# A change to a kernel

A Trainium2 kernel in Tile. Each change is traced through the code before it is run; then its result is given, and at the end why.

## The inputs

From the reference program:

~~~python
D_MODEL = 2048
BATCH = 1
SEQ = 1024
DEPTH = 1
DEC_BATCH = 8
DEC_SEQ = 1
PAST_LEN = 4096
PAGE_SIZE = 128
ATT_HEADS = 8
ATT_KV_HEADS = 2
ATT_HEAD_DIM = 128
ATT_WIDTH = ATT_HEADS * ATT_HEAD_DIM
ATT_KV_WIDTH = ATT_KV_HEADS * ATT_HEAD_DIM
ATT_SCALE = ATT_HEAD_DIM ** -0.5
IDX_HEADS = 16
IDX_DIM = 64
IDX_SCALE = (IDX_HEADS * IDX_DIM) ** -0.5
TOPK_MAX = 256
Q_BLOCK = 128
ML_HEADS = 4
ML_QK_DIM = 128
ML_V_DIM = 256
ML_WIDTH = ML_HEADS * ML_V_DIM
ML_CHUNK = 64
MIX_WIDTH = ATT_WIDTH + ML_WIDTH
RMS_EPS = 1e-6
IN_SIZES = (ATT_WIDTH, ATT_KV_WIDTH, ATT_KV_WIDTH, IDX_HEADS * IDX_DIM, IDX_DIM, IDX_HEADS, ATT_WIDTH,
            ML_HEADS * ML_QK_DIM, ML_HEADS * ML_QK_DIM, ML_WIDTH, ML_HEADS, ML_HEADS, ML_WIDTH, ML_WIDTH)
IN_WIDTH = sum(IN_SIZES)
kernel_name = "hymba_dsa_mlstm_decoder_step"
_drawn_inputs = setup_inputs
def setup_inputs(seed: int = 0) -> dict:
    key = jax.random.key(seed)
    ks = jax.random.split(key, 20)
    n_pages = PAST_LEN // PAGE_SIZE
    used = DEC_BATCH * n_pages
    n_pool = used + max(1, used // 4)
    f32 = jnp.float32
    page_table = jax.random.permutation(ks[0], n_pool)[:used].reshape(DEC_BATCH, n_pages).astype(jnp.int32)
    return {
        'x_prompt': jax.random.normal(ks[1], (BATCH, SEQ, D_MODEL), f32),
        'x_sample': jax.random.normal(ks[2], (DEC_BATCH, DEC_SEQ, D_MODEL), f32),
        'cache_k': jax.random.normal(ks[3], (DEPTH, n_pool, PAGE_SIZE, ATT_KV_HEADS, ATT_HEAD_DIM), f32),
        'cache_v': jax.random.normal(ks[4], (DEPTH, n_pool, PAGE_SIZE, ATT_KV_HEADS, ATT_HEAD_DIM), f32),
        'cache_idx_k': jax.random.normal(ks[5], (DEPTH, n_pool, PAGE_SIZE, IDX_DIM), f32),
        'state_C': 0.1 * jax.random.normal(ks[6], (DEPTH, DEC_BATCH, ML_HEADS, ML_V_DIM, ML_QK_DIM), f32),
        'state_n': 0.5 * jax.random.normal(ks[7], (DEPTH, DEC_BATCH, ML_HEADS, ML_QK_DIM), f32),
        'state_m': jax.random.normal(ks[8], (DEPTH, DEC_BATCH, ML_HEADS), f32),
        'page_table': page_table,
        'norm_w': 1.0 + 0.01 * jax.random.normal(ks[9], (DEPTH, D_MODEL), f32),
        'w_in': jax.random.normal(ks[10], (DEPTH, D_MODEL, IN_WIDTH), f32) * D_MODEL ** -0.5,
        'b_igate': 0.1 * jax.random.normal(ks[11], (DEPTH, ML_HEADS), f32),
        'b_fgate': 3.0 + 0.1 * jax.random.normal(ks[12], (DEPTH, ML_HEADS), f32),
        'ml_norm_w': 1.0 + 0.01 * jax.random.normal(ks[13], (DEPTH, ML_WIDTH), f32),
        'w_out': jax.random.normal(ks[14], (DEPTH, MIX_WIDTH, D_MODEL), f32) * MIX_WIDTH ** -0.5,
        'final_norm_w': 1.0 + 0.01 * jax.random.normal(ks[15], (D_MODEL,), f32),
    }
def setup_inputs(seed=0):
    import zlib
    import numpy as np
    out = dict(_drawn_inputs(seed))
    spreads = {}
    factors = {'norm_w': 3.364,
     'ml_norm_w': 200.0,
     'final_norm_w': 161.337,
     'b_igate': 2.965,
     'cache_k': 3.484,
     'cache_v': 3.563,
     'cache_idx_k': 3.615}
    for name, (base, spread) in spreads.items():
        noise = np.random.default_rng([zlib.crc32(name.encode()), seed]).standard_normal(out[name].shape)
        drawn = base * np.exp(spread * noise) if base else spread * noise
        out[name] = __import__('jax').numpy.asarray(drawn.astype(out[name].dtype))
    for name, factor in factors.items():
        out[name] = (out[name] * factor).astype(out[name].dtype)
    return out
~~~

## The kernel

This version passes the check below. Parts that the changes do not touch are left out, as marked.

~~~python
from contextlib import ExitStack
import numpy as np
import concourse.bass as bass
import concourse.tile as tile
from concourse import bacc, mybir
F32 = mybir.dt.float32
F32R = mybir.dt.float32r
BF16 = mybir.dt.bfloat16
I32 = mybir.dt.int32
AF = mybir.ActivationFunctionType
OP = mybir.AluOpType
AX = mybir.AxisListType
PSUM = bass.MemoryType.PSUM
D = 2048
S = 1024
NB = 8
R = S + NB
# ... lines 18 to 31 left out
MK_SCALE = 128 ** -0.5
NEG = -1e30
POS = 1e30
T_MISC = 0
T_IQ = 1
T_AK = 9
T_AV = 11
T_AQ = 13
T_MQ = 21
T_MK = 25
T_MV = 29
T_G = 37
T_AZ = 53
NT = 61
T_PRE = 58
T_SC = 7
MIXED = {4: ((1, 2, 3), (0,)), 5: ((3, 2), (0, 1)), 6: ((3,), (0, 1, 2))}
PAIRS = 12
K_KEPT = 8
T_S = T_G
HN = 388
PN = 256
C_ID = 0
C_I16 = 128
C_P64 = 144
C_PIX = 145
NCST = 146
C_MCM = 146
C_TRI = 274
C_CAUS = 402
C_I256 = 530
C_G8 = 786
# ... lines 64 to 88 left out
class Job:
    def __init__(self, name, start, end, weight, gen, *conds):
        self.name, self.start, self.end, self.weight, self.gen, self.conds = name, start, end, weight, gen, conds
class Lane:
    def __init__(self, jobs):
        self.jobs = list(jobs)
        self.cur = None
        self.debt = 0.0
        self.done = set()
        self.now = 0
    def _next(self):
        if self.cur is None:
            self.job = self.jobs.pop(0)
            self.left = self.job.weight
            self.cur = self.job.gen()
        try:
            w = next(self.cur)
        except StopIteration:
            self.done.add(self.job.name)
            self.cur = None
            return 0.0
        quarters = max(1.0, self.job.end * 4 - self.now)
# ... lines 111 to 113 left out
    def _ready(self):
        return bool(self.jobs) and self.jobs[0].start * 4 <= self.now and all(f() for f in self.jobs[0].conds)
    def step(self, now):
        self.now = now
        self.debt -= 1.0
        while self.debt < 0:
            if self.cur is None and not self._ready():
# ... lines 121 to 123 left out
    def ensure(self, name):
        while name not in self.done:
            assert self.cur is not None or self.jobs, name
            self._next()
def body(tc, A, stop=None):
    nc = tc.nc
    V, SC, G, PE, SY = nc.vector, nc.scalar, nc.gpsimd, nc.tensor, nc.sync
    ctx = ExitStack()
    fix = ctx.enter_context(tc.tile_pool(name="fix", bufs=1))
    psj = ctx.enter_context(tc.tile_pool(name="psj", bufs=1, space=PSUM))
    psg = ctx.enter_context(tc.tile_pool(name="psg", bufs=5, space=PSUM))
    wst = ctx.enter_context(tc.tile_pool(name="wst", bufs=3))
    cst = fix.tile([128, NCST], F32, name="cst")
    ident = cst[:, C_ID:C_ID + 128]
    nw = fix.tile([128, 16 + 8 + 16], F32, name="nw")
    mlw = nw[:, 16:24]
    fnw = nw[:, 24:40]
    cmask = fix.tile([128, 256], BF16, name="cmask")
    V.memset(cmask, 0.0)
    def spin(n):
        p = psg.tile([128, 512], F32, name="bank")
        for _ in range(n):
# ... lines 146 to 149 left out
    ear = early.enter_context(tc.tile_pool(name="ear", bufs=1, side="right"))
# ... lines 151 to 161 left out
    rstd = fix.tile([128, R], F32, name="rstd")
# ... lines 163 to 183 left out
    def wload(src, cols, pool, raws, bufs, tag=""):
# ... lines 185 to 194 left out
    def wsplit(src, cols, pool, raws, bufs, tie=False, tag=""):
# ... lines 196 to 215 left out
    def row_rstd(accs, out, n, pool, tie=False):
# ... lines 217 to 232 left out
        G.tensor_tensor(r[:, :m], r[:, :m], mhalf.to_broadcast([128, m]), OP.pow)
# ... lines 234 to 248 left out
    def xsplit(k, xr, c0, cn):
        h = xv(k, 0, c0, cn)
        xs = xr[:, c0:c0 + cn]
        a = SC.activation(h, xs, AF.Copy, scale=nw[:, k:k + 1])
        return a, V.scalar_tensor_tensor(xv(k, 1, c0, cn), xs, nw[:, k:k + 1], h.bitcast(F32), OP.mult, OP.subtract)
    def xbegin():
# ... lines 255 to 259 left out
        pin(SY.dma_start(nw, A["nw"]))
        for _, _, load, _ in ws:
# ... lines 262 to 265 left out
        for _, _, load, _ in ws:
# ... lines 267 to 299 left out
    def chunks(t):
        return CHQ if T_IQ <= t < T_AK else CH
    def evac(t, ps, cols, pool=None):
        full = pool.tile([128, R], F32, name="mfull") if t == T_MISC else None
        chs = chunks(t)
        for c, (c0, cn) in enumerate(chs):
            if full is not None:
                e = full[:cols, c0:c0 + cn]
            elif t < T_AK:
# ... lines 309 to 311 left out
            if t >= T_SC:
                SC.activation(e, ps[c][:cols, :cn], AF.Copy, scale=MK_SCALE if T_MK <= t < T_MV else 1.0)
            else:
                V.tensor_tensor(e, ps[c][:cols, :cn], rstd[:cols, c0:c0 + cn], OP.mult)
                if t in MIXED:
                    V.tensor_tensor(e, ps[len(chs) + c][:cols, :cn], e, OP.add)
            cp = min(cn, S - c0)
            if c + 1 == len(chs):
                G.tensor_copy(dec[:cols, t, :], e[:, cp:cn])
            if t == T_MISC:
                pass
            elif t < T_AK:
# ... lines 324 to 335 left out
            elif t < T_AV:
                j = t - T_AK
# ... lines 338 to 343 left out
            elif t < T_MQ:
                j = t - T_AQ
                SY.dma_start(aqS[j // 4][(j % 4) * 128:(j % 4 + 1) * 128, c0:c0 + cp], e[:, :cp])
            else:
                j = t - T_MQ
# ... lines 349 to 382 left out
    def job_index(groups):
        with tc.tile_pool(name="ix", bufs=2) as px:
            ki = [px.tile([128, S], F32R, name=f"ki{x}", bufs=1) for x in range(2)]
            for x in range(2):
                for z in range(2):
                    SY.dma_start(ki[x][z * 64:z * 64 + 64, :].bitcast(F32), kS[x * 64:x * 64 + 64])
            qv = qS.rearrange("(h p) r -> p h r", p=128)
            quads = [(i, h) for blocks in groups for i in blocks for h in range(0, 16, 4)]
            qis = {}
            def load_q(n):
                if n < len(quads):
                    i, h = quads[n]
                    qis[n] = px.tile([128, 4, 128], F32R, name="qi", bufs=2)
                    SY.dma_start(qis[n].bitcast(F32), qv[:, h:h + 4, i * 128:(i + 1) * 128])
            nq = 0
# ... lines 398 to 403 stand in the diff
                for q, i in enumerate(blocks):
                    W = (i + 1) * 128
                    s = px.tile([128, groups[-1][q] * 128 + 128], F32, name=f"s{q}", bufs=1)
                    Sv.append(s)
                    for h in range(16):
                        qi = qis[nq]
                        for c0, cn in cuts(W):
                            p = bank()
                            for x in range(2):
                                PE.matmul(p[:, :cn], qi[:, h % 4, :], ki[x][:, c0:c0 + cn], start=(x == 0), stop=(x == 1))
                            r = px.tile([128, 512], F32, name="rl", bufs=2)
                            SC.activation(r[:, :cn], p[:, :cn], AF.Relu)
# ... lines 416 to 422 left out
                            last = c0 + cn == W
                            nl = cn - 128 if last else cn
                            if nl:
                                V.tensor_scalar(s[:, c0:c0 + nl], r[:, :nl], wv, None, OP.mult)
                            if last:
# ... lines 428 to 446 left out
                for q, W in enumerate(Ws):
# ... lines 448 to 450 left out
                    tops.append(px.tile([128, S], BF16, name="qi" if q < 2 else "rl", bufs=2))
# ... lines 452 to 458 left out
                for bit in range(30, 15, -1):
# ... lines 460 to 463 left out
                    yield sum(Ws) * 0.9 + 1500
# ... lines 465 to 472 left out
                yield sum(Ws) + 1500
                for bit in range(15, -1, -1):
# ... lines 475 to 478 left out
                    yield sum(Ws) * 0.9 + 1500
                for q, i in enumerate(blocks):
                    W = Ws[q]
# ... lines 482 to 496 left out
    def job_att():
        early.close()
        blocks = [(0, i) for i in range(7, -1, -1)] + [(1, i) for i in range(8)]
        pairs = [(g, i, hp) for g, i in blocks for hp in range(2)]
        with tc.tile_pool(name="at", bufs=2) as pa:
            cur = {}
            def load_k(g):
# ... lines 504 to 508 left out
                cur["k"] = kH, kL
            def load_v(g):
                vt = []
                for x in range(2):
                    vt.append(pa.tile([128, 512], F32, name="pP", bufs=6))
                    SY.dma_start(vt[x], avS[g][:, x * 512:x * 512 + 512])
                return vt
            def split_v(vt):
                vH, vL = (pa.tile([128, 8, 128], F32R, name=f"v{x}", bufs=1) for x in "HL")
                for b4 in range(2):
                    p = bank().rearrange("p (a b) -> p a b", a=4)
                    for j in range(4):
                        PE.transpose(p[:, j, :], vt[b4][:, j * 128:j * 128 + 128], ident)
                    bs = slice(b4 * 4, b4 * 4 + 4)
                    SC.copy(vH[:, bs], p)
                    V.tensor_tensor(vL[:, bs], p, vH[:, bs].bitcast(F32), OP.subtract)
                cur["v"] = vH, vL
                cur["rc"] = pa.tile([128, 4, 8], F32, name="rc", bufs=2)
            def load_q(g, i):
                W = (i + 1) * 128
# ... lines 529 to 536 left out
            def split_q(q, bias):
# ... lines 538 to 540 left out
                cur["q"] = qH, q, bias
            def scores(pair, x, S2):
                g, i, hp = pair
                kH, kL = cur["k"]
                qH, qL, bias = cur["q"]
# ... lines 546 to 549 left out
                for hh in range(2):
# ... lines 551 to 558 left out
                    S2["P"][hh].append(P)
# ... lines 560 to 573 left out
            def start():
                return {"st": [pa.tile([128, 6], F32, name="st", bufs=4) for _ in range(2)], "P": [[], []]}
            def groups(pair):
# ... lines 577 to 579 left out
                n0 = sum((k2 + kn) * 128 <= cs[0][1] for k2, kn in gs)
                return gs[:n0], gs[n0:]
            def values(pair, S2, gs):
                g, i, hp = pair
                vH, vL = cur["v"]
# ... lines 585 to 592 left out
                            PE.transpose(pt[:, kk * 256 + hh * 128:kk * 256 + hh * 128 + 128],
                                         S2["P"][hh][x][:, c0 - cs[x][0]:c0 - cs[x][0] + 128], ident)
                    pH, pL = (pa.tile([128, 512], F32R, name=f"pt{x}", bufs=2) for x in "HL")
                    kw = kn * 256
                    SC.copy(pH[:, :kw], pt[:, :kw])
                    V.tensor_tensor(pL[:, :kw], pt[:, :kw], pH[:, :kw].bitcast(F32), OP.subtract)
                    for kk in range(kn):
                        ks_ = slice(kk * 256, kk * 256 + 256)
                        for z, (a_, b_) in enumerate(((vH, pH), (vH, pL), (vL, pH))):
                            PE.matmul(oT[:, :256], a_[:, k2 + kk, :], b_[:, ks_],
                                      start=(k2 + kk == 0 and z == 0), stop=(k2 + kk == i and z == 2))
            cost = [1.0 + (i + 1) * 0.5 for _, i, _ in pairs]
# ... lines 605 to 611 stand in the diff
            now = start()
            scores(pairs[0], 0, now)
            scores(pairs[0], 1, now)
            soft(pairs[0], now)
# ... lines 616 to 621 stand in the diff
                if nxt:
                    if nxt[0] != g:
                        load_k(nxt[0])
                    if nxt[2] == 0:
                        split_q(*pre)
                        if n + 3 < len(pairs):
                            pre = load_q(*blocks[(n + 1) // 2 + 1])
                    new = start()
                    scores(nxt, 0, new)
                values(pair, now, ga)
                if nxt and nxt[0] != g:
                    vt = load_v(nxt[0])
                yield cost[n]
                if nxt:
                    scores(nxt, 1, new)
                    soft(nxt, new)
                values(pair, now, gb)
                for hh in range(2):
                    V.reciprocal(cur["rc"][:, hp * 2 + hh, i:i + 1], now["st"][hh][:, 3:4])
                ob = pa.tile([128, 2, 128], F32, name="ob", bufs=1)
                SC.copy(ob, now["oT"][:, :256].rearrange("p (a b) -> p a b", a=2))
                SY.dma_start(attS[g].rearrange("(j p) r -> p j r", p=128)[:, hp * 2:hp * 2 + 2, i * 128:(i + 1) * 128],
                             ob)
                if nxt is None or nxt[0] != g:
                    p = bank()
                    PE.transpose(p[:32, :128], cur["rc"].rearrange("p h i -> p (h i)"), ident)
                    rt = pa.tile([128, 512], F32, name="pP", bufs=6)[:32, :128]
# ... lines 649 to 656 stand in the diff
    mlc = {}
    def job_gates():
        gT = fix.tile([128, 3, 32], F32, name="gT")
        mlc["gT"] = gT
        with tc.tile_pool(name="gt", bufs=1) as pg:
            ig = pg.tile([32, 128], F32, name="ig")
            fx = pg.tile([32, 128], F32, name="fx")
            bc = pg.tile([32, 2], F32, name="bc")
            SY.dma_start(bc, A["bcol"])
            for h in range(4):
                SY.dma_start(ig[h * 8:h * 8 + 8, :], miscS[80 + h, :S].rearrange("(c t) -> c t", t=128))
                SY.dma_start(fx[h * 8:h * 8 + 8, :], miscS[84 + h, :S].rearrange("(c t) -> c t", t=128))
# ... lines 669 to 719 left out
    def job_ml():
        gT = mlc["gT"]
        with tc.tile_pool(name="ml", bufs=2) as pm:
            C = pm.tile([128, 4, 258], F32, name="C", bufs=1)
            mcm = pm.tile([128, 128], F32, name="mcm", bufs=1)
            SY.dma_start(mcm, A["cst"][:, C_MCM:C_MCM + 128])
            onec = pm.tile([128, 2, 2], F32, name="onec", bufs=1)
            V.memset(onec, 0.0)
            V.memset(onec[:, :, 0:1], 1.0)
            def split(x, name):
                H, L = (pm.tile([128, 2, 128], F32R, name=name + y, bufs=1) for y in "HL")
# ... lines 731 to 733 left out
            def load(c, h0):
                qkv = pm.tile([128, 8, 128], F32, name="qkv")
                SY.dma_start(qkv, mlS[c, :, h0 // 2])
                qk, vT = qkv[:, 0:4], qkv[:, 4:8]
                rb = pm.tile([128, 2, 2, 128], F32, name="rb")
                SY.dma_start(rb.rearrange("p x h t -> p (x h t)"),
                             rowS[c, h0 // 2].rearrange("x h t -> (x h t)").partition_broadcast(128))
                return c, h0, qk, vT, rb
            def col(c, h0, x):
                return gT[:, x, h0 * 8 + c:(h0 + 1) * 8 + c + 1:8].unsqueeze(2).to_broadcast([128, 2, 128])
            def decay(c, h0, qk, vT, rb):
                dk = pm.tile([128, 2], F32, name="dk")
                pin(V.tensor_copy(dk, rb[:, 1, :, 127]))
                d = pm.tile([128, 2, 128], F32, name="d")
                pin(V.tensor_tensor(d, rb[:, 0], col(c, h0, 0), OP.subtract))
                V.tensor_tensor(d, d, mcm.unsqueeze(1).to_broadcast([128, 2, 128]), OP.max)
                SC.activation(d, d, AF.Exp, scale=-1.0)
                qt = pm.tile([128, 2, 128], F32, name="qt", bufs=2)
                V.tensor_tensor(qt, qk[:, 0:2], rb[:, 1], OP.mult)
                return c, h0, qk, vT, dk, d, qt
            def prep(c, h0, qk, vT, dk, d, qt):
# ... lines 755 to 758 left out
                    PE.transpose(pS[:, 2 + hh, :], qk[:, 2 + hh, :], ident)
                pv = bank().rearrange("p (a b) -> p a b", a=2)
                for x in range(4):
                    PE.transpose(pv[:, x // 2, (x % 2) * 128:(x % 2) * 128 + 128], vT[:, x, :], ident)
                V.tensor_tensor(d, pS[:, 0:2], d, OP.mult)
                dH, dL = split(d, "d")
                ks = pm.tile([128, 2, 128], F32, name="ks", bufs=1)
                V.tensor_tensor(ks, pS[:, 2:4], col(c, h0, 1), OP.mult)
                kH, kL = split(ks, "ks")
                aH, aL = (pm.tile([128, 2, 258], F32R, name=f"a{x}", bufs=1) for x in "HL")
                SC.copy(aH[:, :, :256], pv)
                V.tensor_tensor(aL[:, :, :256], pv, aH[:, :, :256].bitcast(F32), OP.subtract)
                G.tensor_copy(aH[:, :, 256:258], onec)
                G.tensor_scalar(aL[:, :, 256:258], onec, 0.0, None, OP.mult)
                return c, h0, dk, qt, ((dH, aH), (dH, aL), (dL, aH)), ((kH, aH), (kH, aL), (kL, aH))
            def main(c, h0, dk, qt, dv, kv):
                nds = []
                for hh in range(2):
                    h = h0 + hh
                    nd = bank()[:, :258]
                    if c:
                        PE.matmul(nd, qt[:, hh, :], C[:, h, :], start=True, stop=False)
                    for z, (l, r) in enumerate(dv):
                        PE.matmul(nd, l[:, hh, :], r[:, hh, :], start=(c == 0 and z == 0), stop=(z == 2))
                    nds.append(nd)
                    cu = bank()[:, :258]
                    for z, (l, r) in enumerate(kv):
                        PE.matmul(cu, l[:, hh, :], r[:, hh, :], start=(z == 0), stop=(z == 2))
                    if c:
                        V.scalar_tensor_tensor(C[:, h, :], C[:, h, :], dk[:, hh:hh + 1], cu, OP.mult, OP.add)
                    else:
                        V.tensor_copy(C[:, h, :], cu)
                st = pm.tile([128, 6, 2], F32, name="st", bufs=4)
                for hh in range(2):
                    h, nd = h0 + hh, nds[hh]
                    V.tensor_scalar(st[:, 0, hh:hh + 1], nd[:, 256:257], -1.0, gT[:, 2, h * 8 + c:h * 8 + c + 1],
                                    OP.mult, OP.max)
                    V.tensor_tensor(st[:, 0, hh:hh + 1], st[:, 0, hh:hh + 1], nd[:, 256:257], OP.max)
                V.reciprocal(st[:, 1], st[:, 0])
                for hh in range(2):
                    hn = pm.tile([128, 256], BF16, name="hn", bufs=1)
                    SC.activation(hn, nds[hh][:, :256], AF.Square, scale=st[:, 1, hh:hh + 1],
                                  accum_out=st[:, 2, hh:hh + 1])
                G.tensor_scalar(st[:, 3], st[:, 2], 1.0 / 256, EPS, OP.mult, OP.add)
                G.tensor_tensor(st[:, 4], st[:, 3], mhalf.to_broadcast([128, 2]), OP.pow)
# ... lines 804 to 810 stand in the diff
                tsl = slice(c * 128, (c + 1) * 128)
                pH = bank().rearrange("p (a b) -> p a b", a=4)
                for hh in range(2):
                    for x in range(2):
                        PE.transpose(pH[:, hh * 2 + x, :], hms[hh][:, x * 128:x * 128 + 128], ident)
                hT = pm.tile([128, 4, 128], F32, name="hT", bufs=1)
                SC.copy(hT, pH)
                SY.dma_start(hS.rearrange("(j p) r -> p j r", p=128)[:, 2 * h0:2 * h0 + 4, tsl], hT)
            steps = [(c, h0) for c in range(8) for h0 in (0, 2)]
            ld = [load(*steps[0]), load(*steps[1])]
            for _ in range(5):
                yield 1
            dcs = [decay(*ld.pop(0))]
            yield 1
            cur = prep(*dcs.pop())
            ld.append(load(*steps[2]))
            dcs = [decay(*ld.pop(0))]
# ... lines 828 to 836 stand in the diff
                if n + 1 < len(steps):
                    cur = prep(*dcs.pop())
                    if n + 2 < len(steps):
                        dcs = [decay(*ld.pop(0))]
                    yield 1
            tail(*mid)
            for h in range(4):
                SY.dma_start(A["C_p"][h], C[:, h, :256])
                SY.dma_start(A["n_p"][h].rearrange("(p o) -> p o", o=1), C[:, h, 256:257])
    slotS = tc.dram_tile([NB, 256], I32, name="slotS")
    krowS = dt_([NB, 1024], "krowS")
    qrowS = dt_([NB, 1024], "qrowS")
# ... lines 849 to 856 left out
    def job_dscore():
        with tc.tile_pool(name="ds", bufs=2, side="right") as pd:
# ... lines 859 to 875 left out
            def fetch(m):
                if m < NB * 4:
                    kp = pd.tile([128, 4, 128], F32, name="kp", bufs=3)
                    pin(G.indirect_dma_start(out=kp.rearrange("p r k -> p (r k)"), out_offset=None, in_=A["cik"],
                                             in_offset=bass.IndirectOffsetOnAxis(ap=idx[:, m:m + 1], axis=0)))
                    kps.append(kp)
# ... lines 882 to 909 left out
    def job_dsel():
        NP1 = NPG + 1
        with tc.tile_pool(name="dq", bufs=1, side="right") as pd:
# ... lines 913 to 1020 left out
    def job_dml():
# ... lines 1022 to 1032 left out
        if True:
# ... lines 1034 to 1042 left out
            for _ in range(4):
# ... lines 1044 to 1060 left out
            mq = dec[:, T_MQ:T_MQ + 4, :]
# ... lines 1062 to 1067 left out
            for _ in range(3):
# ... lines 1069 to 1086 left out
            if True:
# ... lines 1088 to 1094 left out
                nxt = fetch(0, 0)
                for b in range(NB):
                    for u in range(2):
                        bc, Cb = nxt
                        if b * 2 + u + 1 < NB * 2:
                            nxt = fetch(b + u, 1 - u)
# ... lines 1101 to 1121 left out
            G.tensor_tensor(t1, t1, mhalf.unsqueeze(2).to_broadcast([128, 4, NB]), OP.pow)
# ... lines 1123 to 1125 left out
    def job_datt():
        with tc.tile_pool(name="da", bufs=1, side="right") as pd:
# ... lines 1128 to 1140 left out
            pm = pd.tile([128, 2, NB * 72], F32, name="pm")
            V.memset(pm, 0.0)
            def gather(src, b):
                out = []
                for u in range(2):
                    g = pd.tile([128, 256], F32, name="kv", bufs=16)
                    gi = G.indirect_dma_start(out=g, out_offset=None, in_=A[src],
                                         in_offset=bass.IndirectOffsetOnAxis(ap=idxs[:, b, u:u + 1], axis=0))
                    out.append(g)
# ... lines 1150 to 1157 left out
            with tc.tile_pool(name="dq", bufs=1, side="right") as pq:
# ... lines 1159 to 1164 left out
            for b in range(NB):
                if b + 2 < NB:
                    kgs.append(gather("ck", b + 2))
                if b + 2 < NB:
                    qbs.append(qload(b + 2))
                qb, kg = qbs.pop(0), kgs.pop(0)
                for u in range(2):
                    jk = pd.tile([128, 8, 128], F32, name="jk", bufs=1)
                    v = V.tensor_tensor(jk.rearrange("p (v h) d -> p v h d", v=2),
                                    kg[u].rearrange("p (v d) -> p v d", v=2).unsqueeze(2).to_broadcast([128, 2, 4, 128]),
                                    qb.rearrange("p (v h) d -> p v h d", v=2), OP.mult)
                    pin(v)
                    V.tensor_reduce(lT[:, u, b * 8:b * 8 + 8], jk, AX.X, OP.add)
                V.tensor_tensor(kn[:, b, :].rearrange("p (v h) -> p v h", v=2),
                                dec[:, T_AQ:T_AQ + 8, b].rearrange("p (v h) -> p v h", v=2),
                                dec[:, T_AK:T_AK + 2, b].unsqueeze(2).to_broadcast([128, 2, 4]), OP.mult)
                yield 5000
            vgs = [gather("cv", b) for b in range(2)]
            tied.append(1)
# ... lines 1184 to 1191 stand in the diff
            pn = bank()
            PE.matmul(pn[:64, 0:1], kn.rearrange("p b h -> p (b h)"), onesf[:, 0:1], start=True, stop=True)
            st = pd.tile([64, 8], F32, name="st")
            P = pd.tile([64, 256], F32, name="P")
            V.tensor_tensor_reduce(out=P, in0=p2[:64, :256], in1=bias, scale=1.0, scalar=-3e38, op0=OP.add,
                                   op1=OP.max, accum_out=st[:, 0:1])
            V.tensor_tensor(st[:, 1:2], pn[:64, 0:1], bn, OP.add)
            V.tensor_tensor(st[:, 2:3], st[:, 0:1], st[:, 1:2], OP.max)
            V.tensor_scalar(st[:, 2:3], st[:, 2:3], -ATT_SCALE, None, OP.mult)
            SC.activation(P, P, AF.Exp, bias=st[:, 2:3], scale=ATT_SCALE, accum_out=st[:, 3:4])
            SC.activation(st[:, 4:5], st[:, 1:2], AF.Exp, bias=st[:, 2:3], scale=ATT_SCALE)
            V.tensor_tensor(st[:, 3:4], st[:, 3:4], st[:, 4:5], OP.add)
# ... lines 1204 to 1216 left out
            V.tensor_copy(pm.rearrange("p u (b w) -> p u b w", b=NB)[:, :, :, :8],
                          PT[:, 0:2].rearrange("p u (b h) -> p u b h", b=NB))
            for b in range(6, NB):
                vgs.append(gather("cv", b))
# ... lines 1221 to 1227 left out
            for n in range(2 * NB):
                b, u = n // 2, n % 2
                m = PE.matmul(po[:64, :256], pm[:, u, b * 64:b * 64 + 64], vgs[b][u], start=(n == 0), stop=(n == 2 * NB - 1))
# ... lines 1231 to 1246 left out
    def job_norm():
        with tc.tile_pool(name="nr", bufs=3, side="right") as pn:
# ... lines 1249 to 1256 left out
            nxt = [fetch(0), fetch(1)]
            yield 1
            for n in range(16):
                o, r, row = nxt.pop(0)
                pin(V.tensor_tensor(o, o, r, OP.mult))
                if n + 2 < 16:
                    nxt.append(fetch(n + 2))
                yield 1
                SY.dma_start(row, o)
    def att_free():
        return "datt" in lanes[1].done
    def ix_free():
        return "index" in lanes[0].done
    def ix_weight(blocks):
        w = sum((i + 1) * 128 for i in blocks)
# ... lines 1272 to 1283 stand in the diff
    mixb = [[None] * KT for _ in CB]
    mctx = ExitStack()
    pb0 = None
    def mixload(ci, k, pool, tie=False):
        c0, cn = CB[ci]
        h = pool.tile([128, cn], F32R, name=f"mH{k}", bufs=1)
        l = pool.tile([128, cn], F32R, name=f"mL{k}", bufs=1)
        dma = SY.dma_start(l.bitcast(F32), gateV[k, :, c0:c0 + cn])
        if tie:
            pin(dma)
        src = attS[k // 4][(k % 4) * 128:(k % 4 + 1) * 128] if k < 8 else hS[(k - 8) * 128:(k - 7) * 128]
        SY.dma_start(h.bitcast(F32), src[:, c0:c0 + cn])
# ... lines 1296 to 1325 left out
    def proj(ts, hook=None, after=None):
        pss = []
        for x, t in enumerate(ts):
            nc_ = len(chunks(t))
            if x:
                pss.append([bank() for c in range(nc_)])
            else:
                pss.append([psj.tile([128, 512], F32, name=f"pj{(t * nc_ + c) % 3}") for c in range(nc_)])
        for q in range(4):
            ws = []
            for x, t in enumerate(ts):
                cols = NMISC if t == 0 else 128
                with tc.high_priority():
# ... lines 1339 to 1342 left out
                    elif x:
                        ws.append(wsplit(wsrc(t, q), cols, x0, 2, 4, True))
                    else:
                        ws.append(wsplit(wsrc(t, q), cols, wst, 2, 3))
            if hook:
                with tc.high_priority():
                    xloads(q)
            for x, t in enumerate(ts):
                cols = NMISC if t == 0 else 128
                H, L = ws[x]
                for c in range(len(pss[x])):
                    step = lambda: next(norm, None)
                    between = {(2, 0): {0: step}, (2, 1): {0: step, 2: step}}.get((x, c)) if hook and q == 3 else None
                    mm(pss[x][c], cols, t, q, c, H, L, between or {})
            side(ts[0] * 4 + q)
# ... lines 1358 to 1370 stand in the diff
    def xhook(q, ws):
        if q:
            ws.append(wsplit(wsrc(0, q), NMISC, wst, 2, 3, True))
        else:
            ws += xbegin()
    def xloads(q):
        for k in range(max(2, q * 4), q * 4 + 4):
            xload(k)
            if k == 9:
                pin(SY.dma_start(cst, A["cst"][:, :NCST]))
                ctmp = x0.tile([128, 256], F32, name="ctmp", bufs=1)
                pin(SY.dma_start(ctmp, A["cst"][:, C_TRI:C_TRI + 256]))
                pin(V.tensor_copy(trib, ctmp[:, :128]))
                pin(V.tensor_copy(cmask[:, 128:256], ctmp[:, 128:256]))
    norm = row_rstd([acc], rstd, R, x0, True)
    pss = proj((0, 1, 2), xhook)
    with tc.high_priority():
        for _ in norm:
            pass
    x0ctx.close()
    with tc.tile_pool(name="mp", bufs=1) as mp, tc.tile_pool(name="iqp", bufs=1) as iqp, \
            tc.tile_pool(name="rp", bufs=5) as rp:
        with tc.high_priority():
            misc = evac(0, pss[0], NMISC, mp)
        with tc.high_priority():
            for t in (1, 2):
                evac(t, pss[t], 128, iqp)
        ys = {}
        def xfetch(n):
            for k in range(len(ys), min(KT, n)):
                y = ys[k] = rp.tile([128, R], F32, name="y")
# ... lines 1402 to 1408 stand in the diff
                V.tensor_tensor(xv(k, 1, c0, cn), y[:, c0:c0 + cn], h.bitcast(F32), OP.subtract)
            SY.dma_start(xS[k], y)
            xfetch(k + 6)
        plan = list(range(KT))
        slots = {(3, 0): 1, (3, 1): 1, (3, 2): 1, (3, 3): 1, (4, 0): 1, (4, 1): 1, (4, 2): 1, (4, 3): 1, (5, 1): 1,
                 (5, 2): 1, (5, 3): 1, (6, 0): 1, (6, 1): 1, (6, 2): 1, (6, 3): 1, (7, 0): 1}
        def after(t, n):
            with tc.high_priority():
                for _ in range(slots.get((t, n), 0)):
                    rescale(plan.pop(0))
        xfetch(5)
        for t in range(3, T_AK):
            if t in MIXED:
                un, sc = MIXED[t]
                ps = [psj.tile([128, 512], F32, name=f"pj{c}") for c in range(2)] + [bank() for c in range(2)]
                n = 0
                for x, qs in enumerate((un, sc)):
                    for y, q in enumerate(qs):
                        with tc.high_priority():
                            H, L = wsplit(wsrc(t, q), 128, wst, 2, 3)
                        for c in range(2):
                            mm(ps[x * 2 + c], 128, t, q, c, H, L, n0=y, n9=len(qs) - 1)
                        side(t * 4 + n)
                        after(t, n)
# ... lines 1433 to 1439 left out
    def xsums(t, q):
        k = t - T_AK - 1
# ... lines 1442 to 1444 left out
        a11, a21, a12, a22 = (evp.tile([128, CN], F32, name="ev") for _ in range(4))
# ... lines 1446 to 1455 left out
    for t in range(T_AK, T_S - 2):
# ... lines 1457 to 1473 left out
    def fill_load(name, ph):
        out = []
        for k in range(4):
# ... lines 1477 to 1481 left out
            out.append(e[:, :n])
# ... lines 1483 to 1499 left out
    def wfetch(j, v):
# ... lines 1501 to 1507 left out
        elif j == T1:
            t1s[v] = wst.tile([128, 4, 128], F32, name="wraw", bufs=2)
            SY.dma_start(t1s[v], a1)
            adds.append((t1s[v], b1))
        elif j == T3:
            SY.dma_start(slot[j], b1)
            adds.append((slot[j], b2))
    def addup():
        while adds:
            t_, w_ = adds.pop(0)
            G.dma_start(t_, w_, accum_op=OP.add)
# ... lines 1519 to 1526 left out
    def product(ws, ps, reg, first, last):
        H, L = ws
        n = PN if reg[0] == "P" else HN
        for k in range(4):
            for w_, xz, z in ((H, 0, 0), (H, 1, 1), (L, 0, 2)):
                PE.matmul(ps[:, :n], w_[:, k, :], REG[reg][k](xz), start=(first and k == 0 and z == 0),
                          stop=(last and k == 3 and z == 2), skip_group_check=True)
    keep = {}
    parts, free, just = {}, [], []
    ahead = [(v, x, c) for v, (_, n) in enumerate(seq) if any(m == n for _, m in seq[:v])
             for x, c in ((0, 1), (0, 0), (1, 1), (1, 2), (1, 0), (0, 2))]
    def second(v):
        return any(m == seq[v][1] for _, m in seq[:v])
# ... lines 1540 to 1552 left out
    def out(v, x, c, ps, sv=None, eng=SC):
# ... lines 1554 to 1583 left out
        later.append(lambda: (use(n, x, c, e), just.append(e)))
    def fifth(v, ps):
# ... lines 1586 to 1591 left out
        for c in (1, 2):
# ... lines 1593 to 1597 left out
            out_.append(e)
# ... lines 1599 to 1602 left out
    def use(n, x, c, e):
# ... lines 1604 to 1606 left out
        if t < T_G:
            if cp < cn:
                G.tensor_copy(dec[:, t, :], e[:, cp:cn])
            j = t - T_MQ
# ... lines 1611 to 1623 left out
        elif t < T_AZ:
# ... lines 1625 to 1629 left out
            if (n, c) in keep:
# ... lines 1631 to 1634 left out
                G.dma_start(gateS[(8 + gi) * 128:(9 + gi) * 128, c0:c0 + cn], h[:, :cn])
            else:
                keep[n, c] = h
        else:
# ... lines 1639 to 1642 left out
            G.dma_start(gateS[j * 128:(j + 1) * 128, c0:c0 + cn], h[:, :cn])
    def seed(v, dst, src):
        if second(v):
            e, ring = parts.pop((v, 0, 1))
            V.tensor_tensor(dst[:, :HN], src[:, :HN], e[:, :HN], OP.add)
            if ring:
                just.append(e)
        else:
            seed2(dst, src)
    def seed2(dst, src):
        if "index" in lanes[0].done:
# ... lines 1654 to 1660 left out
    for q2 in ((2, 3), (0, 1)):
        for x, t in enumerate((t0, t1)):
            for q in q2:
# ... lines 1664 to 1667 left out
                side(t0 * 4 + st)
# ... lines 1669 to 1694 left out
    now = T_S * 4
# ... lines 1696 to 1702 left out
    for v, (ph, n) in enumerate(seq):
        A_, B_, C_ = pj[v % 2], pj[1 - v % 2], pj[2]
        t = T_S + v
        if t == T_AZ + 4:
            lanes[0].ensure("att")
        if t == T_PRE:
            lanes[0].ensure("ml")
            lanes[1].ensure("norm")
            pb0 = mctx.enter_context(tc.tile_pool(name="pb0", bufs=1, side="right"))
            pend += PRE
        move = v + 1 < len(seq) and seq[v + 1][0] != ph
        if move:
            if t >= T_G:
                lanes[1].ensure("dml")
# ... lines 1717 to 1724 left out
        with hi():
            w1 = split(B21, v)
            if move:
# ... lines 1728 to 1735 left out
        product(w1, B_, "A12", False, True)
        with hi():
            addup()
            out(v, 0, 0, C_)
            w1 = split(T1, v)
            if v + 1 == len(seq):
                for q in range(2):
                    ready.append(wst.tile([128, 4, 128], F32, name="wraw", bufs=2))
                    SY.dma_start(ready[q], A["wo"][0, q])
            if move:
                f2 = fill_load("A12", nx)
                fill(f1)
# ... lines 1748 to 1754 stand in the diff
            seed2(B_, A_)
            w2 = split(B22, v)
            if move:
                f1 = fill_load("S2", nx)
        product(w1, C_, "S1", True, True)
        with hi():
            sv = fifth(v, C_)
            w1 = split(B12, v)
            if move:
# ... lines 1764 to 1770 stand in the diff
            out(v, 1, 1, B_, sv[0])
            if move:
                fill(f1)
                f1 = fill_load("S4", nx)
        product(w2, C_, "P1", True, False)
        with hi():
            w2 = split(T3, v)
            if move:
                fill(f2)
        product(w1, C_, "P0", False, True)
        with hi():
            out(v, 1, 0, C_)
            if move:
                f2 = fill_load("P0", nx)
                fill(f1)
                f3 = fill_load("P1", nx)
# ... lines 1787 to 1793 stand in the diff
            if move:
                free.clear()
                just.clear()
                pfetch(True)
                fill(f2)
                fill(f3)
                f1 = fill_load("S3", nx)
            w1 = split(T4, v)
        if w0:
            product(w0, B_, "A11", True, True)
        product(w1, A_, "A22", False, True)
        with hi():
            out(v, 0, 2, A_, eng=V)
            if w0:
                seed(v + 1, A_, B_)
            if move:
                f2 = fill_load("A22", nx)
                fill(f1)
                k = (turn[0] + 1) % 8
                free.extend(stage[k:] + stage[:k])
                for _ in range(4):
                    pfetch()
                fill(f2)
        if t >= T_AZ + 3 or pair_tiles(n)[1] == T_G - 1:
# ... lines 1818 to 1824 stand in the diff
        mixmake(*mids.pop(0))
    xctx.close()
    evctx.close()
    korder = PRE + tuple(k for k in range(KT) if k not in PRE)
    tm = ctx.enter_context(tc.tile_pool(name="tm", bufs=1))
    yctx = ExitStack()
    pb = yctx.enter_context(tc.tile_pool(name="pb", bufs=2))
    pm = mctx.enter_context(tc.tile_pool(name="pm", bufs=2, side="right"))
    def finish(ys, accs):
        c0, cn = CB[0]
        rs = pb.tile([128, cn], F32, name="rs", bufs=1)
        rr = row_rstd(accs, rs, cn, pb)
        next(rr)
        yield
        for _ in rr:
# ... lines 1840 to 1845 left out
    for k in korder[len(PRE):]:
        mixmake(*mixload(0, k, pm))
# ... lines 1848 to 1850 left out
    for t in range(KT):
        p = bank()[:, :cn]
        n = 0
        for q in range(4):
            with tc.high_priority():
                i = t * 4 + q
                H, L = wsplit(A["wo"][t, q], 128, *((wst, 2, 3) if t == 0 or (i % 7) % 2 else (pm, 4, 4)))
# ... lines 1858 to 1866 left out
        ys.append(y)
        sq = pb.tile([128, cn], F32, name="sq")
        SC.activation(sq if t else acc, y, AF.Square)
        if 0 < t < KT - 1:
            G.tensor_tensor(acc, acc, sq, OP.add)
        if mids:
            mixmake(*mids.pop(0), True, pb)
        if 1 <= t <= len(PRE):
            mids.append(mixload(1, korder[t - 1], tm, True))
# ... lines 1876 to 1878 left out
    pt = ctx.enter_context(tc.tile_pool(name="pt", bufs=1, side="right"))
    ss = pt.tile([128, NBK, 8], F32, name="ss")
    yt = [[None] * 4 for _ in range(NBK)]
# ... lines 1882 to 1896 left out
    def close(g, b, p, f):
# ... lines 1898 to 1901 left out
        if g < 3:
            G.tensor_tensor(y, y, f, OP.mult)
# ... lines 1904 to 1907 left out
        if g == 3:
            V.tensor_scalar(ss[:, b, 5:6], ss[:, b, 3:4], 1.0 / D, ss[:, b, 4:5], OP.mult, OP.add)
            G.tensor_tensor(ss[:, b, 6:7], ss[:, b, 5:6], mhalf, OP.pow)
# ... lines 1911 to 1921 left out
    for g in range(4):
        ps = [bank() if x is None else psj.tile([128, 512], F32, name=f"pj{x}") for x in homes[g]]
        ws = []
        for n in range(KT):
# ... lines 1926 to 1932 left out
            ws.append((H, L))
            for b in range(NBK if g < 3 else 2):
                block(ps[b], b, n, H, L)
            if not g:
                if n < 4:
                    mids.append(mixload(1, korder[len(PRE) + n], pt, True))
# ... lines 1939 to 1942 left out
        if not g:
            for _ in todo:
# ... lines 1945 to 1954 left out
def layout(x_prompt, x_sample, cache_k, cache_v, cache_idx_k, state_C, state_n, state_m, page_table,
# ... lines 1956 to 1969 left out
    a["nw"] = np.concatenate([npa(norm_w)[0].reshape(16, 128).T, npa(ml_norm_w)[0].reshape(8, 128).T,
# ... lines 1971 to 2002 left out
    A = {}
    for name, a in arrays.items():
        A[name] = nc.dram_tensor(f"in_{name}_dram", a.shape, mybir.dt.from_np(a.dtype), kind="ExternalInput").ap()
    for name, shape in OUTS.items():
        A[name] = nc.dram_tensor(f"out_{name}_dram", shape, F32, kind="ExternalOutput").ap()
# ... lines 2008 to 2016 left out
~~~

## The check

Each version is built for the chip and then run in the instruction-level simulator with its race detector on. The run must end, and the outputs must be finite and agree with the reference within bounds. A version can fail by a data race, a semaphore race, a deadlock, NaN or inf, wrong values, a read of memory that it has not written, or a refusal by the build. The simulator fills memory that was never written with NaN and refuses most reads of bytes that still belong to an earlier tile. Tile gives a tile its slot at its first write; tiles of one tag take their slots in the order in which the code first writes them, while other ready work may be reordered; a deadlock over slots is found when the kernel is built. The race detector takes semaphore waits and drains, with what follows from them, as order. Queue order serves between TensorE's matmuls and transposes, except in the row-tile case below; on another engine it does not order a compute instruction's write after an earlier compute instruction's read, whatever the distance. It also counts as data races, when nothing orders them, two engines on one PSUM bank and 32-partition quadrant, reads included; two matmuls from different row tiles of one tiling mode into one bank and quadrant; and two Pool instructions in which different Q7 cores both read or both write the same 16 partitions, the cores being counted from each operand's start partition. A wait on an engine's compute instruction covers its earlier compute instructions. Most reads of SBUF or PSUM bytes last written under another tensor's name are refused, padding included.

## Change 1, to the kernel above

~~~diff
--- before.py
+++ after.py
@@ -398,6 +398,7 @@
             load_q(0)
             load_q(1)
             yield 3000
+            yield 3000
             for blocks in groups:
                 n = len(blocks)
                 Sv = []
@@ -605,7 +606,7 @@
             load_k(0)
             vt = load_v(0)
             pre = load_q(*blocks[0])
-            yield 4
+            yield 6
             split_v(vt)
             split_q(*pre)
             pre = load_q(*blocks[1])
@@ -616,6 +617,8 @@
             yield 2
             for n, pair in enumerate(pairs):
                 g, i, hp = pair
+                if n and pairs[n - 1][0] != g:
+                    split_v(vt)
                 nxt = pairs[n + 1] if n + 1 < len(pairs) else None
                 ga, gb = groups(pair)
                 now["oT"] = bank()
@@ -649,8 +652,6 @@
                     V.tensor_copy(rt, p[:32, :128])
                     SY.dma_start(rcS[g].rearrange("h (i p) -> (h i) p", p=128), rt)
                 if nxt:
-                    if nxt[0] != g:
-                        split_v(vt)
                     now = new
                 yield cost[n]
     rowS = dt_([8, 2, 2, 2, 128], "rowS")
@@ -804,7 +805,7 @@
                 G.tensor_tensor(st[:, 5], st[:, 4], st[:, 1], OP.mult)
                 hms = []
                 for hh in range(2):
-                    hms.append(pm.tile([128, 256], F32, name="hm"))
+                    hms.append(pm.tile([128, 256], F32, name="hm", bufs=4))
                     SC.activation(hms[hh], nds[hh][:, :256], AF.Copy, scale=st[:, 5, hh:hh + 1])
                 return c, h0, hms
             def tail(c, h0, hms):
@@ -828,9 +829,10 @@
             yield 1
             mid = None
             for n in range(len(steps)):
-                if mid:
-                    tail(*mid)
+                last = mid
                 mid = main(*cur)
+                if last:
+                    tail(*last)
                 if n + 3 < len(steps):
                     ld.append(load(*steps[n + 3]))
                 yield 1
@@ -1184,8 +1186,8 @@
             for b in range(2, 6):
                 vgs.append(gather("cv", b))
                 yield 2500
-            yield 2500
-            yield 2500
+            for _ in range(17):
+                yield 2500
             p2 = bank()
             for u in range(2):
                 pin(PE.transpose(p2[:64, u * 128:u * 128 + 128], lT[:, u, :], ident))
@@ -1272,12 +1274,12 @@
         return 16 * (w * 1.53 + 100 * len(blocks)) + 7.0 * w + 31 * (w * 0.9 + 1500) + 6000 + w + 1500
     groups = ((2, 3, 4), (5, 6, 7))
     lanes = [Lane([Job("gates", T_AK, T_AK + 1.5, 8500, job_gates),
-                   Job("index", T_AK, 30.0, 3000 + sum(map(ix_weight, groups)), lambda: job_index(groups)),
-                   Job("att", T_MQ, 47.0, 2 * 2 * sum(2 * (1 + (i + 1) * 0.5) for i in range(8)) + 6, job_att, att_free),
+                   Job("index", T_AK, 30.0, 6000 + sum(map(ix_weight, groups)), lambda: job_index(groups)),
+                   Job("att", T_MQ, 47.75, 2 * 2 * sum(2 * (1 + (i + 1) * 0.5) for i in range(8)) + 8, job_att, att_free),
                    Job("ml", T_G, T_PRE, 38, job_ml)]),
              Lane([Job("dscore", T_AK, 18, 16 + 128 + 2, job_dscore),
                    Job("dsel", T_AK, 30.0, 2000 + 31 * 1700 + 10000 + 16 * 2800 + 2000, job_dsel),
-                   Job("datt", T_MQ, 35.5, 7500 + 8 * 5000 + 10 * 2500 + 3000 + 3000 + 3000, job_datt, ix_free),
+                   Job("datt", T_MQ, 37.25, 7500 + 8 * 5000 + 25 * 2500 + 3000 + 3000 + 3000, job_datt, ix_free),
                    Job("dml", T_G + 0.25, T_G + 10, 20000 + 16 * 2500 + 5000, job_dml),
                    Job("norm", T_G + 12.5, T_G + 20, 17, job_norm, lambda: "att" in lanes[0].done)])]
     gateV = gateS.rearrange("(k p) r -> k p r", p=128)
@@ -1358,13 +1360,13 @@
             if after:
                 after(ts[0], q)
         return pss
-    def side(now):
-        for lane in lanes:
+    def side(now, jobs=True):
+        for lane in lanes if jobs else ():
             lane.step(now)
         if len(mids) > 3 or mids and not pend:
             for _ in range(2):
                 mixmake(*mids.pop(0), True)
-        for k in pend[:2]:
+        for k in pend[:2] if now > T_PRE * 4 else ():
             mids.append(mixload(0, pend.pop(0), pb0, True))
     pend = []
     mids = []
@@ -1402,7 +1404,7 @@
                 pin(SY.dma_start(y, A["xT"][k]))
         def rescale(k):
             y = ys[k]
-            V.scalar_tensor_tensor(y, y, nw[:, k:k + 1], rstd, OP.mult, OP.mult)
+            G.scalar_tensor_tensor(y, y, nw[:, k:k + 1], rstd, OP.mult, OP.mult)
             for c0, cn in CH if k < 4 else (CH[0], (PN, R - PN)):
                 h = xv(k, 0, c0, cn)
                 SC.copy(h, y[:, c0:c0 + cn])
@@ -1748,7 +1750,7 @@
                 fill(f2)
         flush(1)
         pump(v + (not move))
-        side(now)
+        side(now, not move)
         product(w2, A_, "S2", False, True)
         with hi():
             out(v, 0, 1, B_)
@@ -1764,7 +1766,7 @@
                 f2 = fill_load("S1", nx)
         flush(1)
         pump(v + (not move))
-        side(now + 1)
+        side(now + 1, not move)
         product(w2, B_, "S4", False, True)
         with hi():
             addup()
@@ -1787,7 +1789,7 @@
             w0 = split(B11, v + 1) if v + 1 < len(seq) else None
         flush(1)
         pump(v + (not move))
-        side(now + 2)
+        side(now + 2, not move)
         product(w2, A_, "S3", False, True)
         with hi():
             out(v, 1, 2, A_, sv[1])
@@ -1818,7 +1820,7 @@
             flush()
         flush(1)
         pump(v + (not move))
-        side(now + 3)
+        side(now + 3, not move)
         now += 4
     flush()
     while mids:
~~~

### Trace

1. The diff, in order.
 - `job_index`: one more `yield 3000`. No tile.
 - `job_att`: `yield 4` becomes `yield 6`; the second `split_v(vt)` moves across `now = new` and `yield cost[n]` to the head of the next trip. Tags `pP`, `vH`, `vL`, `rc`, one or more banks of `psg`.
 - `job_ml`: `hm` gets `bufs=4`; `tail` of the previous step comes after `main` of the present one. Tags `hm`, `hT`, banks.
 - `job_datt`: two `yield 2500` become 17.
 - Job table: weights of `index`, `att`, `datt`, and ends of `att` and `datt`.
 - `side`: flag `jobs`, and `pend` is served only once `now > T_PRE * 4`.
 - `rescale`: the `scalar_tensor_tensor` moves from `V` to `G`.
 - Four `side` calls pass `not move`.

2. Yield counts against weights. Index adds 3000 and its weight goes from 3000 to 6000. Att goes from 4 to 6 and its constant from 6 to 8. In datt the loop over `range(2, 6)` gives 4 yields of 2500, with 17 after them 21; the old count was 4 + 2 = 6 against a constant of 10, leaving 4 in unprinted lines, and 21 + 4 = 25 is the new constant. All agree.

3. `split_v` moved. Pairs 0..15 have g = 0, and 16..31 have g = 1. At n = 15, `nxt[0] != g`: `load_k(1)`, `scores(nxt, 0, new)`, `values(pair, now, ga)`, `vt = load_v(1)`, then `scores(nxt, 1, new)`, `values(pair, now, gb)`, the reciprocal into `cur["rc"]`, the transpose of `rc`, `rt`. Does a reader of the old `vH` or old `rc` fall after the split? All of those stand before `yield cost[n]`. At n = 16 the test `pairs[15][0] != g` holds, and `split_v(vt)` runs before `now["oT"] = bank()` and before `values` fetches `cur["v"]`. At n = 0 the guard is false, but `split_v(vt)` has run in the prologue. At n = 17 both pairs have g = 1. The first-write order inside the job is unchanged.

4. Do the `pP` tiles of `vt` survive the yield? They hold two of six slots until the transposes read them. Only lane 0 uses this pool, and lane 0 is suspended at that yield, so no `pP` tile is first written in between. The slot sequence is identical. The question closes on the generator being the only user.

5. Banks over the yield: `split_v` holds no bank when it returns, and at this yield `now["oT"]` of pair 15 has already been copied to `ob`. Fewer live banks cross it, not more.

6. `job_ml`. Trip n = 0: `last` = None, `mid = main(step 0)` writes hm slots 0, 1; no tail. n = 1: `last` = step 0, `main` writes hm slots 2, 3, then `tail` reads slots 0, 1. n = 2: slots 0, 1 again, whose readers are the transposes of tail 0, already issued. n = 15: `main(15)`, `tail(14)`; after the loop `tail(*mid)` gives step 15. Sixteen tails for sixteen steps. With two slots main 1 would have had to wait: it needs slots read by tail 0, which comes later. Four buffers avoid that wait. The new tiles add 2 × 1 KiB per partition; the total of the open pools cannot be formed from the printed lines.

7. Banks in `job_ml`. `main` takes nd, cu, nd, cu. Each cu is read by the C update, each nd last by the `SC.activation` into `hms`. `tail` then takes `pH` as a fifth request. All readers of the four earlier banks are issued before it, so nothing waits on later code. Does `tail` use anything that `main(n)` overwrote? It reads only `hms` and `ident`; `st`, `C` and `qt` are not touched. `hT` has one buffer, freed by its DMA. No hole here.

8. `G.scalar_tensor_tensor(y, y, nw[:, k:k + 1], rstd, OP.mult, OP.mult)`. Operands: `y` [128, 1032] F32 from pool `rp`, `nw` column F32, `rstd` [128, 1032] F32 in `fix`, all SBUF. GpSimd cannot touch PSUM, and none is touched. The output equals in0 exactly, element for element. All 128 partitions start at 0, so every Q7 core works on its own 16. Readers are `SC.copy`, the V subtract and the `SY` DMA to `xS[k]`, all cross-engine and given waits by Tile. Whether the builder takes this opcode on Pool the Trainium skill does not say; the printed code uses Pool for `tensor_tensor` and `tensor_scalar` with fp32, nothing with both a scalar and two tensors. Multiplication by two factors in fp32 gives the same value up to rounding.

9. `side(now, jobs)`. With `jobs` false the loop is over `()`; the mids and pend parts remain. At a move, a whole trip's four steps fall away. `_next` scales by `end * 4 - now`, so the later steps do more. Drains remain: `ensure("dml")`, `ensure("att")` at T_AZ + 4 = 57, `ensure("ml")` and `ensure("norm")` at 58. `mixload` of hS and attS comes after them.

10. `pend`. It is filled at t = 58; side(232) no longer takes any, side(233) takes two. Trips 58, 59, 60 make 12 calls, 11 remain, 22 places. PRE's length is in left-out lines, but PRE is a subset of KT = 16 entries, so it is emptied.

11. Lane coupling. `att` waits for `datt`, and `att` begins with `early.close()` on the right side, where `ear` lies. `datt` now ends near 37.25 × 4 = 149, and `dml` may start at (37 + 0.25) × 4 = 149. Could `dml` open a right-side pool above `ear` before `early.close()`? In one `side`, lane 0 steps first. If datt's StopIteration falls at 148, dml is not ready (149 > 148), and att closes `early` at 149 first. If it falls at 149, dml can start in that same step. Lines 111 to 113 and lines of dml are left out, so the print fixes neither the exact quarter nor whether dml opens a right-side pool.

12. Weighing. Steps 3 to 7 close the reorders by slot counts; semaphores all come from Tile. The riskiest new access is the `hm` pair kept over `main`, closed by `bufs=4`. What stays open are two build matters: the Pool opcode and the pool stack near quarter 149; no printed line shows either failing. The forecast is a pass, with a build refusal as the chief alternative.

Verdict before the run: it passes the check (chance of passing: 68 in 100).

### Result

The version was refused by the build.

~~~text
ValueError: I-926: Engine Pool is invalid for TensorScalarPtr instruction. Must be DVE. A scalar_tensor_tensor runs only on the Vector engine (DVE), and the compiler refuses the program. Use nc.vector.scalar_tensor_tensor
  line 1437, in body: ps = proj((t,), after=after)[0]
  line 1361, in proj: after(ts[0], q)
  line 1420, in after: rescale(plan.pop(0))
  line 1407, in rescale: G.scalar_tensor_tensor(y, y, nw[:, k:k + 1], rstd, OP.mult, OP.mult)
~~~

## Trying a fix

Step 8 left this opcode open: the message's I-926 refuses `G.scalar_tensor_tensor` at line 1407 as TensorScalarPtr on Pool, which must be DVE. A Pool repair needs another instruction; two `G.tensor_tensor` products, with the `nw` column broadcast as `mhalf` already is, keep the moved work and its exact order of multiplication.

~~~diff
--- before.py
+++ after.py
@@ -1405,5 +1405,6 @@
         def rescale(k):
             y = ys[k]
-            G.scalar_tensor_tensor(y, y, nw[:, k:k + 1], rstd, OP.mult, OP.mult)
+            G.tensor_tensor(y, y, nw[:, k:k + 1].to_broadcast([128, R]), OP.mult)
+            G.tensor_tensor(y, y, rstd, OP.mult)
             for c0, cn in CH if k < 4 else (CH[0], (PN, R - PN)):
                 h = xv(k, 0, c0, cn)
~~~

Pool takes `G.tensor_tensor` elsewhere, also with a broadcast column. Both products run in place over 128 partitions from partition 0, so each Q7 core keeps its own rows, and no tile is added. The refusal stopped the build at tile 3, so later parts were never built: the pool stack near quarter 149 and the space for four `hm` buffers stay open. A pass is likelier than one of these failing. Chance of passing: 72 in 100.

The patched version was refused by the build.

~~~text
ValueError: Not enough space for pool "nr" with 12 kb per partition, max_allocated=0 in MemoryType.SB. There was 11.375 kb per partition left
  Pool allocated at kernel.py:1250
  line 2017, in kernel: nc = build(arrays)
  line 2012, in build: body(tc, A)
  line 1957, in body: ctx.close()
~~~

### A second try, on top of the first

The opcode refusal is gone, and a space fault that it hid now shows. Pool `nr`, opened by `job_norm`, asks 12 kb per partition where 11.375 are left: 0.625 short. `norm` starts from T_G + 12.5, while `ml`, which comes after `att` and runs to T_PRE, is likely still open. There `bufs=4` on `hm` adds two slots of 256 F32, 2 kb; without them 13.375 would be left. Three slots would fit, but the second `hm` of `main` would then wait for a `tail` written later. A repair has to give back both slots and keep the matmuls of `main` ahead of the previous `tail`. Calling that `tail` inside `main`, just before `hms` is filled, puts the old pair's last reads before the new pair's first writes, so two slots suffice.

~~~diff
--- before.py
+++ after.py
@@ -773,5 +773,5 @@
                 G.tensor_scalar(aL[:, :, 256:258], onec, 0.0, None, OP.mult)
                 return c, h0, dk, qt, ((dH, aH), (dH, aL), (dL, aH)), ((kH, aH), (kH, aL), (kL, aH))
-            def main(c, h0, dk, qt, dv, kv):
+            def main(c, h0, dk, qt, dv, kv, last):
                 nds = []
                 for hh in range(2):
@@ -804,7 +804,9 @@
                 G.tensor_tensor(st[:, 4], st[:, 3], mhalf.to_broadcast([128, 2]), OP.pow)
                 G.tensor_tensor(st[:, 5], st[:, 4], st[:, 1], OP.mult)
+                if last:
+                    tail(*last)
                 hms = []
                 for hh in range(2):
-                    hms.append(pm.tile([128, 256], F32, name="hm", bufs=4))
+                    hms.append(pm.tile([128, 256], F32, name="hm"))
                     SC.activation(hms[hh], nds[hh][:, :256], AF.Copy, scale=st[:, 5, hh:hh + 1])
                 return c, h0, hms
@@ -830,8 +832,5 @@
             mid = None
             for n in range(len(steps)):
-                last = mid
-                mid = main(*cur)
-                if last:
-                    tail(*last)
+                mid = main(*cur, mid)
                 if n + 3 < len(steps):
                     ld.append(load(*steps[n + 3]))
~~~

Pool `ml` returns to its old size, so `nr` should find 13.375 kb if `ml` is its neighbour. At the moved `tail` only the two `nd` banks are live, and `pH` makes three of five; its transposes need only the old `hm` pair, so no cycle arises. Sixteen tails still run. Later pools after the refused one, and the shifted lane times, remain untried; a pass is likelier than another refusal. Chance of passing: 77 in 100.

The patched version passed the check.

The run confirms that the patched version builds and passes; it was not run on a chip. The patch cures the fault for the check, and gives up only the four `hm` slots and `tail` after the whole of `main`. That `nr` and `ml` overlap is inferred from the job table. "only the two `nd` banks are live" holds within `job_ml`; lines of `job_dml` are left out. "need only the old `hm` pair" omits `ident`. "A repair has to give back both slots" is too strict: 0.625 kb was missing, so three slots with the old `tail` called before the second new `hm` is written would also fit, and so might bytes saved in another tag.

## Why change 1 failed

Two rules decide the case, both from the build. A TensorScalarPtr instruction made by `scalar_tensor_tensor` belongs on the Vector engine; before the change this call stood on `V`, and `tensor_tensor` is accepted on Pool.

The second rule is that pools open at the same time share each partition's space, so a pool is refused when its request exceeds what its neighbours leave. Before the change `tail` came before the next `main`, so `hm` managed with two slots. Putting `tail` after `main` made the change ask for four. The runs bear out that this growth mattered: with two slots again, and `tail` called inside `main` before the new `hm` pair is written, the build goes through.

On a chip. The build refuses this version, so no program exists and nothing reaches a chip.

The trace in hindsight. Step 8 named the doubtful opcode, and step 12 kept it open but still forecast a pass. The printed code gave a hint: `xsplit`, the old `rescale` and the C update in `main` all issue `scalar_tensor_tensor` on `V`, while the printed Pool compute calls are `tensor_tensor`, `tensor_scalar` and `tensor_copy`. That points to the rule without proving it.

Step 6 counted the 2 × 1 KiB of new `hm` tiles and said that the total could not be formed. Step 12 then dropped the space from its list of open matters, naming only the Pool opcode and the pool stack, and so missed the second refusal. Step 6's remark that with two slots `main` would have to wait holds for `tail` after the whole of `main`, and the patched version calls `tail` earlier.

Step 11's pool-stack question brought no refusal in the patched version, which keeps the changed job table. Step 10's count holds if the trips end at `NT` = 61; the lines that make `seq` are left out. Step 5's "Fewer live banks" does not follow from its reason: `split_v` returns without a bank in hand in either place, so the printed code shows no more banks held over the yield, but not fewer.

To carry over. When a change moves an instruction to another engine, check that the engine accepts that opcode before checking operands and memory. When it adds slots to a tag, keep the added bytes among the open risks if the total cannot be formed, and see whether an earlier last read would make the slots unnecessary.
